# A change to a kernel

A Trainium2 kernel in Tile. Each change is traced through the code before it is run; then its result is given, and at the end why.

## The inputs

From the reference program:

~~~python
D_MODEL = 1024
BATCH = 1
SEQ = 256
DEPTH = 2
HEAD_DIM = 64
N_A_LAYERS = DEPTH // 2
N_B_LAYERS = DEPTH - N_A_LAYERS
DIFF_HEADS = D_MODEL // (2 * HEAD_DIM)
DIL_GROUPS = ((128, 1), (512, 4), (2048, 16))
N_GROUPS = len(DIL_GROUPS)
DIL_HEADS = D_MODEL // HEAD_DIM
D_FF = 4 * D_MODEL
ROPE_THETA = 10000.0
BLOCK = 128
LAM_STD = 0.1
EPS = 1e-6
kernel_name = 'yoco_diffattn_dilated_hybrid'
_drawn_inputs = setup_inputs
def setup_inputs(seed: int = 0) -> dict:
    key = jax.random.key(seed)
    ks = jax.random.split(key, 21)
    f32 = jnp.float32
    nA, nB, G, D = N_A_LAYERS, N_B_LAYERS, N_GROUPS, HEAD_DIM
    def w(k, shape, fan_in):
        return jax.random.normal(k, shape, f32) * (fan_in ** -0.5)
    def gain(k, shape):
        return 1.0 + 0.02 * jax.random.normal(k, shape, f32)
    return {
        'x': jax.random.normal(ks[0], (BATCH, SEQ, D_MODEL), f32),
        'a_norm': gain(ks[1], (nA, D_MODEL)),
        'a_w_qkv': w(ks[2], (nA, D_MODEL, 3 * D_MODEL), D_MODEL),
        'a_q_gain': gain(ks[3], (nA, D)),
        'a_k_gain': gain(ks[4], (nA, D)),
        'a_lam_q1': LAM_STD * jax.random.normal(ks[5], (nA, D), f32),
        'a_lam_k1': LAM_STD * jax.random.normal(ks[6], (nA, D), f32),
        'a_lam_q2': LAM_STD * jax.random.normal(ks[7], (nA, D), f32),
        'a_lam_k2': LAM_STD * jax.random.normal(ks[8], (nA, D), f32),
        'a_sub_gain': gain(ks[9], (nA, 2 * D)),
        'a_w_o': w(ks[10], (nA, D_MODEL, D_MODEL), D_MODEL),
        'kv_norm': gain(ks[11], (D_MODEL,)),
        'kv_w': w(ks[12], (D_MODEL, 2 * G * DIL_HEADS * D), D_MODEL),
        'kv_k_gain': gain(ks[13], (G, D)),
        'b_norm': gain(ks[14], (nB, D_MODEL)),
        'b_w_q': w(ks[15], (nB, D_MODEL, G * DIL_HEADS * D), D_MODEL),
        'b_q_gain': gain(ks[16], (nB, G, D)),
        'b_w_o': w(ks[17], (nB, DIL_HEADS * D, D_MODEL), DIL_HEADS * D),
        'm_norm': gain(ks[18], (DEPTH, D_MODEL)),
        'm_w_up': w(ks[19], (DEPTH, D_MODEL, D_FF), D_MODEL),
        'm_w_down': w(ks[20], (DEPTH, D_FF, D_MODEL), D_FF),
    }
def setup_inputs(seed=0):
    import zlib
    import numpy as np
    out = dict(_drawn_inputs(seed))
    spreads = {}
    factors = {'a_q_gain': 3.164,
     'a_k_gain': 4.032,
     'a_lam_q1': 8.0,
     'a_sub_gain': 3.535,
     'kv_norm': 8.0,
     'kv_k_gain': 8.0,
     'b_norm': 8.0,
     'b_q_gain': 8.0,
     'm_norm': 2.679}
    for name, (base, spread) in spreads.items():
        noise = np.random.default_rng([zlib.crc32(name.encode()), seed]).standard_normal(out[name].shape)
        drawn = base * np.exp(spread * noise) if base else spread * noise
        out[name] = __import__('jax').numpy.asarray(drawn.astype(out[name].dtype))
    for name, factor in factors.items():
        out[name] = (out[name] * factor).astype(out[name].dtype)
    return out
~~~

## The kernel

This version passes the check below.

~~~python
import math
from contextlib import ExitStack
import numpy as np
import concourse.bass as bass
import concourse.tile as tile
from concourse import mybir
from concourse._compat import with_exitstack
F32 = mybir.dt.float32
F32R = mybir.dt.float32r
AF = mybir.ActivationFunctionType
ALU = mybir.AluOpType
AX = mybir.AxisListType
P = 128
S = 256
NT = S // P
DM = 1024
KT = DM // P
HD = 64
NH = DM // HD
HP = NH // 2
G = 3
DILATION = (1, 4, 16)
SPAN = 128
DFF = 4 * DM
FC = 256
NFC = DFF // FC
EPS = 1e-6
NEG = -1.0e30
LAM_INIT = 0.8 - 0.6 * math.exp(-0.3 * 0)
WSLOT = 2048
ORDER = np.arange(S).reshape(HD, 2, 2).transpose(1, 0, 2).reshape(S)
WAIT_A = (2, 2, 4, 2, 3)
WAIT_B = (2, 2, 2, 2, 2, 3)
SUB = ((2, 0, 1), (3, 4, 5))
class Weights:
    def __init__(self, nc, pool, chunks, raws, halves):
        self.nc, self.pool, self.chunks, self.raws, self.halves = nc, pool, chunks, raws, halves
        self.raw, self.parts = {}, {}
        self.half = 0
        self.done = 0
        self.dma = 0
    def fetch_part(self, c, i):
        src, n = self.chunks[c]
        if i == 0:
            self.raw[c] = self.pool.tile([P, WSLOT], F32, name="raw", tag="raw")
        sl = slice(i * (n // 2), (i + 1) * (n // 2))
        self.nc.sync.dma_start(self.raw[c][:, sl], src[:, sl])
        self.dma = c + 1
    def fetch(self, stop=None):
        while self.dma < min(len(self.chunks) if stop is None else stop, self.half // 2 + self.raws):
            src, n = self.chunks[self.dma]
            t = self.pool.tile([P, WSLOT], F32, name="raw", tag="raw")
            self.nc.sync.dma_start(t[:, :n], src)
            self.raw[self.dma] = t
            self.dma += 1
    def split_half(self):
        c, i = divmod(self.half, 2)
        if c >= len(self.chunks) or self.half >= self.done + self.halves:
            return False
        hi = self.pool.tile([P, WSLOT // 2], F32R, name="whi", tag="whi", bufs=self.halves)
        lo = self.pool.tile([P, WSLOT // 2], F32R, name="wlo", tag="wlo", bufs=self.halves)
        self.parts[c, i] = hi, lo
        n = self.chunks[c][1] // 2
        raw = self.raw[c][:, i * n:(i + 1) * n]
        self.nc.scalar.activation(hi[:, :n], raw, AF.Copy)
        self.nc.vector.tensor_tensor(lo[:, :n], raw, hi[:, :n].bitcast(F32), op=ALU.subtract)
        self.half += 1
        self.fetch()
        return True
    def get(self, c, i):
        while self.half <= 2 * c + i:
            assert self.split_half()
        return self.parts[c, i]
    def release(self, c, i):
        self.done = 2 * c + i + 1
    def pump(self):
        for _ in range(2):
            if self.half < self.done + self.halves - 1:
                self.split_half()
@with_exitstack
def trunk(ctx, tc, a):
    nc = tc.nc
    const = ctx.enter_context(tc.tile_pool(name="const", bufs=1))
    wpool = ctx.enter_context(tc.tile_pool(name="wpool", bufs=3))
    hpool = ctx.enter_context(tc.tile_pool(name="hpool", bufs=1))
    small = ctx.enter_context(tc.tile_pool(name="small", bufs=6))
    wk = ctx.enter_context(tc.tile_pool(name="wk", bufs=2))
    banks = ctx.enter_context(tc.tile_pool(name="banks", bufs=8, space=bass.MemoryType.PSUM))
    def accum():
        return banks.tile([P, 512], F32, name="acc", tag="bank")
    def wps():
        return banks.tile([P, 512], F32, name="wps", tag="bank")
    chunks, at = [], {}
    def plan(key, src, n):
        at[key] = len(chunks)
        chunks.append((src, n))
    def plan_mlp(layer):
        for j in range(NFC + 1):
            if j < NFC:
                plan(("up", layer, j), a["wup"][layer, j], KT * FC)
            if j > 0:
                plan(("dn", layer, j - 1), a["wdn"][layer, j - 1], 2 * DM)
    for hd in range(KT):
        for i in range(2):
            plan(("A", hd, i), a["wA"][hd, i], 4 * 384)
    for i in range(4):
        plan(("oA", i), a["woA"][i], 2 * DM)
    plan_mlp(0)
    for hp in range(HP):
        for i in range(3):
            for j in range(2):
                plan(("B", hp, i, j), a["wB"][hp, i, j], 4 * 384)
    for i in range(4):
        plan(("oB", i), a["woB"][i], 2 * DM)
    plan_mlp(1)
    W = Weights(nc, wpool, chunks, raws=3, halves=5)
    x0 = hpool.tile([P, NT, DM], F32, name="x0", tag="hKh")
    xin = a["x"].rearrange("(t p) d -> p t d", p=P)
    ident = const.tile([P, P], F32, name="ident")
    nc.sync.dma_start(ident, a["ident"])
    gcol = const.tile([P, 5 * KT + 1], F32, name="gcol")
    nc.sync.dma_start(x0[:, :, 0:512], xin[:, :, 0:512])
    nc.sync.dma_start(gcol, a["gcol"])
    W.fetch_part(0, 0)
    nc.sync.dma_start(x0[:, :, 512:], xin[:, :, 512:])
    W.fetch_part(0, 1)
    gr = hpool.tile([P, 10, HD], F32, name="gr", tag="hKl")
    ghead = gr[:, 0:2, :]
    rope = gr[:, 2:6, :].rearrange("p (t c) d -> p t c d", t=NT)
    nc.sync.dma_start(ghead, a["ghead"][None, 0:2, :].to_broadcast([P, 2, HD]))
    nc.sync.dma_start(gr[:, 2:6, :], a["rope"][:, 0:4, :])
    W.fetch(2)
    mask = const.tile([P, 10, P], F32, name="mask")
    nc.sync.dma_start(mask, a["mask"].rearrange("p (b k) -> p b k", k=P))
    lamv = gr[:, 6:10, :].rearrange("p (a b) d -> p a b d", a=2)
    nc.sync.dma_start(lamv, a["lamv"][None, :, :, :].to_broadcast([P, 2, 2, HD]))
    W.fetch()
    x = const.tile([P, NT, DM], F32, name="x")
    half = const.tile([P, 8], F32, name="half")
    nc.gpsimd.memset(half, -0.5)
    warm = const.tile([P, 1], F32, name="warm")
    nc.scalar.activation(warm, half[:, 0:1], AF.Exp)
    tabA = hpool.tile([P, NT, 2, 4, HD], F32, name="tabA", tag="tabA")
    tabB = const.tile([P, 2, NT, 2, 5, HD], F32, name="tabB")
    def tables_A():
        for t in range(NT):
            for i in range(2):
                nc.gpsimd.tensor_tensor(
                    tabA[:, t, :, 2 * i:2 * i + 2, :], rope[:, t, :, None, :].to_broadcast([P, 2, 2, HD]),
                    ghead[:, None, i:i + 1, :].to_broadcast([P, 2, 2, HD]), op=ALU.mult)
    def tables_B(ghead, rope):
        for t in range(NT):
            for i in range(2):
                for e, g, n in ((0, 1, 2), (2, 0, 3)):
                    nc.gpsimd.tensor_tensor(
                        tabB[:, i, t, :, e:e + n, :], rope[:, t, :, None, :].to_broadcast([P, 2, n, HD]),
                        ghead[:, None, G * i + g:G * i + g + n, :].to_broadcast([P, 2, n, HD]), op=ALU.mult)
    nlam = const.tile([P, 1], F32, name="nlam")
    sgain = const.tile([P, 1], F32, name="sgain")
    def lambda_():
        lprod = wk.tile([P, 2, HD], F32, name="lprod", tag="T")
        nc.vector.tensor_tensor(lprod, lamv[:, :, 0, :], lamv[:, :, 1, :], op=ALU.mult)
        ls = const.tile([P, 4], F32, name="ls")
        nc.vector.reduce_sum(ls[:, 0:2], lprod, axis=AX.X)
        le = const.tile([P, 2], F32, name="le")
        nc.scalar.activation(le, ls[:, 0:2], AF.Exp)
        nc.vector.tensor_tensor(ls[:, 2:3], le[:, 1:2], le[:, 0:1], op=ALU.subtract)
        nc.vector.tensor_scalar(nlam, ls[:, 2:3], -LAM_INIT, None, op0=ALU.add)
        nc.vector.tensor_scalar(sgain, gcol[:, 5 * KT:5 * KT + 1], 1.0 - LAM_INIT, None, op0=ALU.mult)
    active = []
    def tick():
        W.pump()
        for ent in list(active):
            if ent[1] > 0:
                ent[1] -= 1
                continue
            try:
                ent[1] = next(ent[0]) - 1
            except StopIteration:
                active.remove(ent)
    def start(gen):
        ent = [gen, 0]
        active.append(ent)
        return ent
    def finish(ent):
        while ent in active:
            tick()
    def square_sums(ssx, x, n):
        for t in range(NT):
            junk = wk.tile([P, 768], F32, name="junk", tag="T")
            nc.scalar.activation(junk[:, :512], x[:, t, n * 512:(n + 1) * 512], AF.Square,
                                 accum_out=ssx[:, n * NT + t:n * NT + t + 1])
    def rms(ssx, name, square):
        ss = small.tile([P, 8], F32, name="ssum", tag="ssum")
        nc.vector.tensor_tensor(ss[:, :NT], ssx[:, 0:NT], ssx[:, NT:2 * NT], op=ALU.add)
        ms = small.tile([P, 8], F32, name="ms", tag="ms")
        nc.vector.tensor_scalar(ms[:, :NT], ss[:, :NT], 1.0 / DM, EPS, op0=ALU.mult, op1=ALU.add)
        r = const.tile([P, 2 * NT], F32, name=name)
        if square:
            nc.vector.reciprocal(r[:, :NT], ms[:, :NT])
        else:
            nc.gpsimd.tensor_tensor(r[:, :NT], ms[:, :NT], half[:, :NT], op=ALU.pow)
            nc.vector.tensor_scalar(r[:, NT:], ms[:, :NT], EPS, None, op0=ALU.mult)
        return [r[:, t:t + 1] for t in range(2 * NT)]
    def make_hT(x, n, outs):
        pss = []
        for q in range(2):
            ps = wps()
            for k in range(2):
                kt = 4 * n + 2 * q + k
                for t in range(NT):
                    nc.tensor.transpose(ps[:, k * S + t * P:k * S + (t + 1) * P],
                                        x[:, t, kt * P:(kt + 1) * P], ident)
            pss.append(ps)
        for gi, hi, lo in outs:
            for q in range(2):
                kts = [(k, 4 * n + 2 * q + k) for k in range(2)]
                for k, kt in kts:
                    g = gcol[:, gi * KT + kt:gi * KT + kt + 1]
                    nc.scalar.activation(hi[:, kt, :], pss[q][:, k * S:(k + 1) * S], AF.Copy, scale=g)
                for k, kt in kts:
                    g = gcol[:, gi * KT + kt:gi * KT + kt + 1]
                    nc.vector.scalar_tensor_tensor(lo[:, kt, :], pss[q][:, k * S:(k + 1) * S], g,
                                                   hi[:, kt, :].bitcast(F32), op0=ALU.mult, op1=ALU.subtract)
    def pair_tiles(tag):
        hi = hpool.tile([P, KT, S], F32R, name=f"{tag}h", tag=f"{tag}h")
        lo = hpool.tile([P, KT, S], F32R, name=f"{tag}l", tag=f"{tag}l")
        return hi, lo
    def gemm_half(pss, h, key, j, i, n):
        hh, hl = h
        wh, wl = W.get(at[(*key, j)], i)
        for t in range(NT):
            tok = slice(t * P, (t + 1) * P)
            ps = pss[t][:, :n]
            for k in range(2):
                kt = 4 * j + 2 * i + k
                c = slice(k * n, (k + 1) * n)
                nc.tensor.matmul(ps, hh[:, kt, tok], wh[:, c], start=kt == 0, stop=False)
                nc.tensor.matmul(ps, hh[:, kt, tok], wl[:, c], start=False, stop=False)
                nc.tensor.matmul(ps, hl[:, kt, tok], wh[:, c], start=False, stop=kt == KT - 1)
        W.release(at[(*key, j)], i)
    def gemm(h, key, n):
        pss = [accum() for _ in range(NT)]
        for j in range(2):
            for i in range(2):
                gemm_half(pss, h, key, j, i, n)
                if not (j == 1 and i == 1):
                    tick()
        return pss
    def windows(tab):
        return bass.AP(tensor=tab.tensor, offset=tab.offset, ap=[tab.ap[0], tab.ap[1], [2 * HD, 2], [1, 3 * HD]])
    def qk_rows(ps, nsub, eps, tab):
        n = nsub * HD
        sq = wk.tile([P, 384], F32, name="sq", tag="sq")
        nc.scalar.activation(sq[:, :n], ps[:, :n], AF.Square)
        T = wk.tile([P, 2, 384], F32, name="T", tag="T")
        nc.vector.tensor_tensor(T[:, :, :n].rearrange("p c (h d) -> p c h d", h=2),
                                ps[:, None, :n].to_broadcast([P, 2, n]).rearrange("p c (h d) -> p c h d", h=2),
                                tab, op=ALU.mult)
        ss = small.tile([P, 8], F32, name="ss", tag="ss")
        nc.vector.reduce_sum(ss[:, :nsub], sq[:, :n].rearrange("p (h d) -> p h d", d=HD), axis=AX.X)
        ms = small.tile([P, 8], F32, name="ms", tag="ms")
        nc.vector.tensor_scalar(ms[:, :nsub], ss[:, :nsub], 1.0 / HD, eps, op0=ALU.mult, op1=ALU.add)
        u = T[:, 0]
        t1 = T[:, 1, :n]
        swapped = bass.AP(tensor=t1.tensor, offset=t1.offset + HD // 2,
                          ap=[t1.ap[0], [HD, nsub], [-(HD // 2), 2], [1, HD // 2]])
        nc.gpsimd.tensor_tensor(
            u[:, :n].rearrange("p (h a d) -> p h a d", a=2, d=HD // 2),
            T[:, 0, :n].rearrange("p (h a d) -> p h a d", a=2, d=HD // 2), swapped, op=ALU.add)
        f = small.tile([P, 8], F32, name="f", tag="f")
        nc.gpsimd.tensor_tensor(f[:, :nsub], ms[:, :nsub], half[:, :nsub], op=ALU.pow)
        qn = wk.tile([P, 384], F32, name="qn", tag="qn", bufs=6)
        nc.gpsimd.tensor_tensor(
            qn[:, :n].rearrange("p (h d) -> p h d", d=HD), u[:, :n].rearrange("p (h d) -> p h d", d=HD),
            f[:, :nsub, None].to_broadcast([P, nsub, HD]), op=ALU.mult)
        return qn
    def split(out_hi, out_lo, ps):
        nc.scalar.activation(out_hi, ps, AF.Copy)
        nc.vector.tensor_tensor(out_lo, ps, out_hi.bitcast(F32), op=ALU.subtract)
    def scores(ps, qh, ql, kh, kl, rows, qs, ks):
        nc.tensor.matmul(ps, qh[rows, qs], kh[rows, ks], start=True, stop=False)
        nc.tensor.matmul(ps, qh[rows, qs], kl[rows, ks], start=False, stop=False)
        nc.tensor.matmul(ps, ql[rows, qs], kh[rows, ks], start=False, stop=True)
    def block(b):
        return slice(b * P, (b + 1) * P)
    KALL = slice(S, 2 * S)
    def masked(out, ps, m, init, mx):
        nc.vector.tensor_tensor_reduce(out, ps, m, 1.0, init, ALU.add, ALU.max, mx)
    def boundary(group, add, outs, ssx, first):
        for t in range(NT):
            group(t, 0)
            add(t, 0)
            tick()
        group(0, 1)
        add(0, 1)
        make_hT(x, 0, outs)
        square_sums(ssx, x, 0)
        group(1, 1)
        add(1, 1)
        first(0)
        make_hT(x, 1, outs)
        square_sums(ssx, x, 1)
        first(1)
    class OutProj:
        def __init__(self, key, oh, ol):
            self.key, self.oh, self.ol = key, oh, ol
            self.acc = [[accum() for _ in range(2)] for _ in range(NT)]
        def mm(self, kt, t, n):
            wh, wl = W.get(at[(self.key, kt // 2)], kt % 2)
            tok = slice(t * P, (t + 1) * P)
            c = slice(n * 512, (n + 1) * 512)
            ps = self.acc[t][n]
            nc.tensor.matmul(ps, self.oh[:, kt, tok], wh[:, c], start=kt == 0, stop=False)
            nc.tensor.matmul(ps, self.oh[:, kt, tok], wl[:, c], start=False, stop=False)
            nc.tensor.matmul(ps, self.ol[:, kt, tok], wh[:, c], start=False, stop=kt == KT - 1)
        def body(self, kt):
            for t in range(NT):
                for n in range(2):
                    self.mm(kt, t, n)
                tick()
            W.release(at[(self.key, kt // 2)], kt % 2)
        def group(self, t, n):
            for kt in range(KT - 2, KT):
                self.mm(kt, t, n)
            if t == 1 and n == 1:
                W.release(at[(self.key, 3)], 1)
        def add(self, t, n):
            xs = x[:, t, n * 512:(n + 1) * 512]
            nc.vector.tensor_tensor(xs, self.acc[t][n], xs, op=ALU.add)
    class Mlp:
        def __init__(self, layer, h):
            self.layer, self.h = layer, h
            self.ps = [None, None]
        def up_mm(self, j, f, kts):
            wh, wl = W.get(at[("up", self.layer, j)], f)
            o = self.ps[f]
            for kt in kts:
                c = slice(kt * P, (kt + 1) * P)
                nc.tensor.matmul(o, wh[:, c], self.h[0][:, kt, :], start=kt == 0, stop=False)
                nc.tensor.matmul(o, wh[:, c], self.h[1][:, kt, :], start=False, stop=False)
                nc.tensor.matmul(o, wl[:, c], self.h[0][:, kt, :], start=False, stop=kt == KT - 1)
        def relu2(self, srcs):
            rl = wk.tile([P, 512], F32, name="rl", tag="sm")
            for src, sl in srcs:
                nc.scalar.activation(rl[:, sl], src, AF.Relu)
            sq = wk.tile([P, 512], F32, name="usq", tag="T")
            nc.vector.tensor_tensor(sq, rl, rl, op=ALU.mult)
            uh = wk.tile([P, 512], F32R, name="uh", tag="ph")
            ul = wk.tile([P, 512], F32R, name="ul", tag="pl")
            split(uh, ul, sq)
            return uh, ul
        def first(self, i):
            if i == 0:
                self.ps = [wps()[:, :S], wps()[:, :S]]
            for f in range(2):
                self.up_mm(0, f, range(4 * i, 4 * i + 4))
                if i == 1:
                    W.release(at[("up", self.layer, 0)], f)
                tick()
            if i == 1:
                self.u = self.relu2([(self.ps[f], slice(f * S, (f + 1) * S)) for f in range(2)])
        def up(self, j):
            ps = wps()
            self.ps = [ps[:, f * S:(f + 1) * S] for f in range(2)]
            for f in range(2):
                self.up_mm(j, f, range(KT))
                W.release(at[("up", self.layer, j)], f)
                if f == 0:
                    tick()
            u = self.relu2([(ps, slice(0, 512))])
            tick()
            return u
        def down_mm(self, j, u, f, t, n):
            dh, dl = W.get(at[("dn", self.layer, j)], f)
            uh, ul = u
            tok = slice(f * S + t * P, f * S + (t + 1) * P)
            c = slice(n * 512, (n + 1) * 512)
            first, last = j == 0 and f == 0, j == NFC - 1 and f == 1
            ps = self.acc[t][n]
            nc.tensor.matmul(ps, uh[:, tok], dh[:, c], start=first, stop=False)
            nc.tensor.matmul(ps, uh[:, tok], dl[:, c], start=False, stop=False)
            nc.tensor.matmul(ps, ul[:, tok], dh[:, c], start=False, stop=last)
        def run(self, rr):
            self.rr = rr
            u = self.u
            self.acc = [[accum() for _ in range(2)] for _ in range(NT)]
            for j in range(1, NFC):
                nu = self.up(j)
                if j == NFC - 1:
                    self.tail = [u, nu]
                    return
                for f in range(2):
                    for t in range(NT):
                        for n in range(2):
                            self.down_mm(j - 1, u, f, t, n)
                    W.release(at[("dn", self.layer, j - 1)], f)
                    tick()
                u = nu
        def group(self, t, n):
            for i in range(2):
                for f in range(2):
                    self.down_mm(NFC - 2 + i, self.tail[i], f, t, n)
            if t == 1 and n == 1:
                W.release(at[("dn", self.layer, NFC - 1)], 1)
        def add(self, t, n):
            xs = x[:, t, n * 512:(n + 1) * 512]
            nc.vector.scalar_tensor_tensor(xs, self.acc[t][n], self.rr[t], xs, op0=ALU.mult, op1=ALU.add)
    def attn_A(hd, qr, kr, vt, oh, ol):
        yield WAIT_A[0]
        tp = wps()
        for i, (tiles, c) in enumerate(((qr, 0), (kr, P))):
            for t in range(NT):
                nc.tensor.transpose(tp[:, i * S + t * P:i * S + (t + 1) * P], tiles[t][:, c:c + P], ident)
        th = wk.tile([P, 512], F32R, name="th", tag="th")
        tl = wk.tile([P, 512], F32R, name="tl", tag="tl")
        split(th, tl, tp)
        yield WAIT_A[1]
        mx = small.tile([P, 4], F32, name="mx", tag="mx")
        den = small.tile([P, 2, 2], F32, name="den", tag="den")
        sm = wk.tile([P, 2, 3 * P], F32, name="smA", tag="sm")
        for c in range(2):
            rows = slice(c * HD, (c + 1) * HD)
            sc = wps()
            scores(sc[:, 0:S], th, tl, th, tl, rows, block(1), KALL)
            scores(sc[:, S:S + P], th, tl, th, tl, rows, block(0), slice(S, S + P))
            masked(sm[:, c, 0:S], sc[:, 0:S], mask[:, 8:10, :].rearrange("p b k -> p (b k)"),
                   -3e38, mx[:, 2 + c:3 + c])
            masked(sm[:, c, S:S + P], sc[:, S:S + P], mask[:, 9, :], -3e38, mx[:, c:c + 1])
        nm = small.tile([P, 4], F32, name="nm", tag="nm")
        nc.vector.tensor_scalar(nm, mx, -(HD ** -0.5), None, op0=ALU.mult)
        for c in range(2):
            for q, cols in ((1, slice(0, S)), (0, slice(S, S + P))):
                nc.scalar.activation(sm[:, c, cols], sm[:, c, cols], AF.Exp, bias=nm[:, 2 * q + c:2 * q + c + 1],
                                     scale=HD ** -0.5, accum_out=den[:, q, c:c + 1])
        cf = small.tile([P, 2, 2], F32, name="cf", tag="cf")
        nc.vector.reciprocal(cf[:, :, 0], den[:, :, 1])
        nc.vector.scalar_tensor_tensor(cf[:, :, 0], cf[:, :, 0], nlam, den[:, :, 0], op0=ALU.mult, op1=ALU.mult)
        nc.vector.scalar_tensor_tensor(cf[:, :, 1], den[:, :, 0], EPS, den[:, :, 0], op0=ALU.mult, op1=ALU.mult)
        for q, cols in ((1, slice(0, S)), (0, slice(S, S + P))):
            nc.vector.scalar_tensor_tensor(sm[:, 0, cols], sm[:, 1, cols], cf[:, q, 0:1], sm[:, 0, cols],
                                           op0=ALU.mult, op1=ALU.add)
        yield WAIT_A[2]
        pp = wps()
        for i in range(3):
            nc.tensor.transpose(pp[:, block(i)], sm[:, 0, block(i)], ident)
        ph = wk.tile([P, 3, P], F32R, name="phA", tag="ph")
        pl = wk.tile([P, 3, P], F32R, name="plA", tag="pl")
        with tc.high_priority(100):
            split(ph, pl, pp[:, :384].rearrange("p (b q) -> p b q", b=3))
        yield WAIT_A[3]
        po = wps()
        for q in range(2):
            o2 = po[:, q * 2 * P:(q + 1) * 2 * P]
            for j in range(q + 1):
                b = j if q else 2
                nc.tensor.matmul(o2, ph[:, b], vt[:, j], start=j == 0, stop=False)
                nc.tensor.matmul(o2, pl[:, b], vt[:, j], start=False, stop=j == q)
        pov = po.rearrange("p (q l d) -> p q l d", q=2, l=2)
        oc = wk.tile([P, 2, P], F32, name="oc", tag="sq")
        nc.scalar.activation(oc, pov[:, :, 1, :], AF.Copy)
        orow = wk.tile([P, 2, P], F32, name="orow", tag="oT")
        nc.vector.tensor_tensor(orow, pov[:, :, 0, :], oc, op=ALU.add)
        oss = small.tile([P, 2], F32, name="oss", tag="oss")
        for q in range(2):
            nc.scalar.activation(oc[:, q, :], orow[:, q, :], AF.Square, accum_out=oss[:, q:q + 1])
        ms = small.tile([P, 8], F32, name="ms", tag="ms")
        nc.vector.scalar_tensor_tensor(ms[:, :2], oss, 1.0 / P, cf[:, :, 1], op0=ALU.mult, op1=ALU.add)
        ors = small.tile([P, 2], F32, name="ors", tag="ors")
        nc.gpsimd.tensor_tensor(ors, ms[:, :2], half[:, :2], op=ALU.pow)
        for q in range(2):
            nc.scalar.activation(orow[:, q, :], orow[:, q, :], AF.Copy, scale=ors[:, q:q + 1])
        yield WAIT_A[4]
        pt = wps()
        for q in range(2):
            nc.tensor.transpose(pt[:, block(q)], orow[:, q, :], ident)
        ptv = pt[:, :S].rearrange("p (m h l) -> p h m l", h=2, l=2)
        for t in range(NT):
            o = oh[:, hd, block(t)].rearrange("p (m l) -> p m l", l=2)
            nc.scalar.activation(o, ptv[:, t], AF.Copy, scale=sgain)
            nc.vector.scalar_tensor_tensor(ol[:, hd, block(t)].rearrange("p (m l) -> p m l", l=2), ptv[:, t], sgain,
                                           o.bitcast(F32), op0=ALU.mult, op1=ALU.subtract)
    def attn_B(hp, qr, kr, vts, kd, oh, ol):
        def both(hh):
            tp = wps()
            for i, tiles in enumerate((qr, kr)):
                for t in range(NT):
                    c = 4 * hh * HD
                    nc.tensor.transpose(tp[:, i * S + t * P:i * S + (t + 1) * P], tiles[t][:, c:c + P], ident)
            q2 = wk.tile([P, 2, S], F32R, name="q2", tag="q2", bufs=1)
            nc.scalar.activation(q2[:, 0], tp[:, :S], AF.Copy)
            for g in range(2):
                rows = slice(g * HD, (g + 1) * HD)
                nc.scalar.activation(kd[rows, 0, :, g, :], tp[rows, S:].rearrange("p (b k) -> p b k", b=NT), AF.Copy)
            nc.vector.tensor_tensor(q2[:, 1], tp[:, :S], q2[:, 0].bitcast(F32), op=ALU.subtract)
            for g in range(2):
                rows = slice(g * HD, (g + 1) * HD)
                nc.vector.tensor_tensor(kd[rows, 1, :, g, :], tp[rows, S:].rearrange("p (b k) -> p b k", b=NT),
                                        kd[rows, 0, :, g, :].bitcast(F32), op=ALU.subtract)
            return q2
        yield WAIT_B[0]
        tp = wps()
        for i, tiles in enumerate((qr, kr)):
            for t in range(NT):
                nc.tensor.transpose(tp[:, i * S + t * P:i * S + (t + 1) * P], tiles[t][:, P:2 * P], ident)
        th = wk.tile([P, 512], F32R, name="th", tag="th")
        tl = wk.tile([P, 512], F32R, name="tl", tag="tl")
        split(th, tl, tp)
        q2 = both(0)
        yield WAIT_B[1]
        sms = []
        for hh in range(2):
            rows = slice(hh * HD, (hh + 1) * HD)
            mx = small.tile([P, 2], F32, name="mx", tag="mx")
            den = small.tile([P, 2], F32, name="den", tag="den")
            sm = wk.tile([P, 2, 4 * P], F32, name="sm", tag="sm")
            for b in range(2):
                sc = wps()
                scores(sc[:, 0:S], th, tl, th, tl, rows, block(b), KALL)
                s2 = sc[:, S:]
                nc.tensor.matmul(s2, q2[:, 0, block(b)], kd[:, 0, b].rearrange("p g k -> p (g k)"),
                                 start=True, stop=False)
                nc.tensor.matmul(s2, q2[:, 0, block(b)], kd[:, 1, b].rearrange("p g k -> p (g k)"),
                                 start=False, stop=False)
                nc.tensor.matmul(s2, q2[:, 1, block(b)], kd[:, 0, b].rearrange("p g k -> p (g k)"),
                                 start=False, stop=True)
                masked(sm[:, b, :], sc, mask[:, 4 * b:4 * b + 4, :].rearrange("p b k -> p (b k)"),
                       -3e38, mx[:, b:b + 1])
            if hh == 0:
                q2 = both(1)
            nm = small.tile([P, 2], F32, name="nm", tag="nm")
            nc.vector.tensor_scalar(nm, mx, -(HD ** -0.5), None, op0=ALU.mult)
            for b in range(2):
                nc.scalar.activation(sm[:, b, :], sm[:, b, :], AF.Exp, bias=nm[:, b:b + 1], scale=HD ** -0.5,
                                     accum_out=den[:, b:b + 1])
            rd = small.tile([P, 2], F32, name="rd", tag="rd")
            nc.vector.reciprocal(rd, den)
            for b in range(2):
                nc.scalar.activation(sm[:, b, :], sm[:, b, :], AF.Copy, scale=rd[:, b:b + 1])
            sms.append(sm)
            yield WAIT_B[2 + hh]
        oT = wk.tile([P, S], F32, name="oT", tag="oT")
        for hh in range(2):
            rows = slice(hh * HD, (hh + 1) * HD)
            ph = wk.tile([P, 2, 4, P], F32R, name="ph", tag="ph")
            pl = wk.tile([P, 2, 4, P], F32R, name="pl", tag="pl")
            for b in range(2):
                pp = wps()
                for i in range(4):
                    nc.tensor.transpose(pp[:, block(i)], sms[hh][:, b, block(i)], ident)
                with tc.high_priority(100):
                    split(ph[:, b], pl[:, b], pp.rearrange("p (i q) -> p i q", i=4))
            yield WAIT_B[4 + hh]
            po = wps()
            pv = po[:, :S].rearrange("p (b q) -> p b q", b=2)
            lhs = [[vts[j][:, SUB[hh][g]].rearrange("p l d -> p (l d)") for j in range(NT)] for g in range(G)]
            steps = [(pv, lhs[0][0], lambda p: p[:, :, 0, :])]
            for g in (1, 2):
                for b in range(2):
                    steps.append((po[:, block(b)], lhs[g][b], lambda p, b=b, g=g: p[:, b, 1 + g, :]))
            steps.append((pv, lhs[0][1], lambda p: p[:, :, 1, :]))
            for i, (o, l, f) in enumerate(steps):
                nc.tensor.matmul(o, l, f(ph), start=i == 0, stop=False, skip_group_check=True)
                nc.tensor.matmul(o, l, f(pl), start=False, stop=i == len(steps) - 1, skip_group_check=True)
            ot = wk.tile([P, S], F32, name="ot", tag="sq")
            nc.scalar.activation(ot[rows, :], po[HD:2 * HD, :S], AF.Copy)
            nc.vector.tensor_tensor(oT[rows, :], po[0:HD, :S], ot[rows, :], op=ALU.add)
        split(oh[:, hp, :], ol[:, hp, :], oT)
    h = pair_tiles("hT")
    ssx = small.tile([P, 4], F32, name="ssx", tag="ssx")
    make_hT(x0, 0, [(0, *h)])
    W.get(0, 0)
    make_hT(x0, 1, [(0, *h)])
    W.get(0, 1)
    square_sums(ssx, x0, 0)
    square_sums(ssx, x0, 1)
    ra = rms(ssx, "rA", False)
    tables_A()
    oh, ol = pair_tiles("oT")
    gens = []
    for hd in range(KT):
        vt = wk.tile([P, NT, 2, P], F32R, name="v", tag="v", bufs=3)
        qns = []
        pss = gemm(h, ("A", hd), 384)
        for t in range(NT):
            ps = pss[t]
            qns.append(qk_rows(ps, 4, ra[NT + t], tabA[:, t].rearrange("p c (h g) d -> p c h (g d)", h=2)))
            nc.scalar.activation(vt[:, t, 0, :], ps[:, 256:384], AF.Copy, scale=ra[t])
            nc.vector.scalar_tensor_tensor(vt[:, t, 1, :], ps[:, 256:384], ra[t],
                                           vt[:, t, 0, :].bitcast(F32), op0=ALU.mult, op1=ALU.subtract)
        tick()
        if hd == 0:
            nc.sync.dma_start(x, a["xp"].rearrange("(t p) d -> p t d", p=P))
            lambda_()
        gens.append(start(attn_A(hd, qns, qns, vt, oh, ol)))
    op = OutProj("oA", oh, ol)
    for kt in range(KT - 2):
        finish(gens[kt])
        op.body(kt)
    for kt in range(KT - 2, KT):
        finish(gens[kt])
    h = pair_tiles("hT")
    ssx = small.tile([P, 4], F32, name="ssx", tag="ssx")
    mlp = Mlp(0, h)
    boundary(op.group, op.add, [(1, *h)], ssx, mlp.first)
    gr = hpool.tile([P, 10, HD], F32, name="grB", tag="oTh")
    nc.sync.dma_start(gr[:, 0:6, :], a["ghead"][None, 2:8, :].to_broadcast([P, 6, HD]))
    nc.sync.dma_start(gr[:, 6:10, :], a["rope"][:, 4:8, :])
    tables_B(gr[:, 0:6, :], gr[:, 6:10, :].rearrange("p (t c) d -> p t c d", t=NT))
    kd = hpool.tile([P, 2, NT, 2, P], F32R, name="kd", tag="tabA")
    nc.gpsimd.memset(kd.bitcast(F32), 0.0)
    mlp.run(rms(ssx, "rM0", True))
    hq = pair_tiles("hT")
    hk = pair_tiles("hK")
    ssx = small.tile([P, 4], F32, name="ssx", tag="ssx")
    acc0 = []
    def first_B(i):
        if i == 0:
            acc0.extend([accum(), accum()])
        for j in range(2):
            gemm_half(acc0, hq, ("B", 0, 0), i, j, 384)
            if not (i == 1 and j == 1):
                tick()
    boundary(mlp.group, mlp.add, [(3, *hq), (2, *hk)], ssx, first_B)
    rb = rms(ssx, "rB", False)
    oh, ol = pair_tiles("oT")
    gens = []
    for hp in range(HP):
        rows = [[None] * NT, [None] * NT]
        vts = []
        for i, hx in ((0, hq), (1, hk), (2, hk)):
            pss = acc0 if hp == 0 and i == 0 else gemm(hx, ("B", hp, i), 384)
            for t in range(NT):
                ps = pss[t]
                if i < 2:
                    rows[i][t] = qk_rows(ps, 2 * G, rb[NT + t], windows(tabB[:, i, t]))
                else:
                    vt = wk.tile([P, 2 * G, 2, HD], F32R, name="v", tag="v", bufs=3)
                    psv = ps[:, :384].rearrange("p (g d) -> p g d", d=HD)
                    nc.scalar.activation(vt[:, :, 0, :], psv, AF.Copy, scale=rb[t])
                    nc.vector.scalar_tensor_tensor(vt[:, :, 1, :], psv, rb[t], vt[:, :, 0, :].bitcast(F32),
                                                   op0=ALU.mult, op1=ALU.subtract)
                    vts.append(vt)
            tick()
        gens.append(start(attn_B(hp, rows[0], rows[1], vts, kd, oh, ol)))
    op = OutProj("oB", oh, ol)
    for kt in range(KT - 2):
        finish(gens[kt])
        op.body(kt)
    for kt in range(KT - 2, KT):
        finish(gens[kt])
    h = pair_tiles("hT")
    ssx = small.tile([P, 4], F32, name="ssx", tag="ssx")
    mlp = Mlp(1, h)
    boundary(op.group, op.add, [(4, *h)], ssx, mlp.first)
    mlp.run(rms(ssx, "rM1", True))
    out = a["out"].rearrange("(t p) d -> p t d", p=P)
    for t in range(NT):
        for n in range(2):
            mlp.group(t, n)
            mlp.add(t, n)
            nc.sync.dma_start(out[:, t, n * 512:(n + 1) * 512], x[:, t, n * 512:(n + 1) * 512])
def _consts():
    f32 = np.float32
    inv = f32(1.0) / (f32(10000.0) ** (np.arange(0, HD, 2, dtype=f32) / f32(HD)))
    ang = np.arange(S, dtype=f32)[:, None] * inv[None, :]
    c, s = np.cos(ang), np.sin(ang)
    rope = np.stack([np.concatenate([c, c], 1), np.concatenate([s, -s], 1)], 1)
    rope = np.stack([rope.reshape(NT, P, 2, HD), rope[ORDER].reshape(NT, P, 2, HD)])
    rope = np.ascontiguousarray(rope.transpose(2, 0, 1, 3, 4)).reshape(P, 8, HD).astype(f32)
    d = ORDER[:, None] - ORDER[None, :]
    m = [np.where((d >= 0) & (d % r == 0) & (d <= SPAN * r), 0.0, NEG).astype(f32) for r in DILATION]
    tok = np.arange(S)
    causal = np.where(tok[P:, None] >= tok[None, :], 0.0, NEG).astype(f32)
    mask = []
    for b in range(NT):
        blk = slice(b * P, (b + 1) * P)
        mask += [m[0][blk], m[1][blk, blk], m[2][blk, blk]]
    mask = np.concatenate(mask + [causal], axis=1)
    return {"ident": np.eye(P, dtype=f32), "rope": rope, "mask": np.ascontiguousarray(mask)}
def _layout(i):
    a = dict(_consts())
    a["x"] = np.asarray(i["x"])[0]
    a["xp"] = a["x"][ORDER]
    def col(g):
        return np.asarray(g).reshape(KT, P).T
    a["gcol"] = np.concatenate(
        [col(i["a_norm"][0]), col(i["m_norm"][0]), col(i["kv_norm"]), col(i["b_norm"][0]), col(i["m_norm"][1]),
         np.asarray(i["a_sub_gain"][0])[:, None]], axis=1)
    a["ghead"] = np.concatenate(
        [np.asarray(i["a_q_gain"]), np.asarray(i["a_k_gain"]), np.asarray(i["b_q_gain"])[0],
         np.asarray(i["kv_k_gain"])], axis=0)
    a["lamv"] = np.stack([np.stack([i["a_lam_q1"][0], i["a_lam_k1"][0]]),
                          np.stack([i["a_lam_q2"][0], i["a_lam_k2"][0]])])
    w = np.asarray(i["a_w_qkv"])[0].reshape(2, 4, P, 3, KT, P)
    a["wA"] = w.transpose(4, 0, 2, 1, 3, 5).reshape(KT, 2, P, 4 * 384)
    def kt2(w):
        return np.asarray(w).reshape(4, 2, P, DM).transpose(0, 2, 1, 3).reshape(4, P, 2 * DM)
    a["woA"] = kt2(i["a_w_o"][0])
    a["woB"] = kt2(i["b_w_o"][0])
    def heads(w):
        w = np.asarray(w).reshape(2, 4, P, G, HP, 2, HD).transpose(4, 0, 2, 1, 5, 3, 6)
        order = sorted((SUB[h][g], h, g) for h in range(2) for g in range(G))
        return np.stack([w[:, :, :, :, h, g] for _, h, g in order], axis=4).reshape(HP, 2, P, 4 * 384)
    kv = np.asarray(i["kv_w"])
    a["wB"] = np.stack([heads(i["b_w_q"][0]), heads(kv[:, :G * DM]), heads(kv[:, G * DM:])], axis=1)
    up = np.asarray(i["m_w_up"]).reshape(2, KT, P, NFC, FC // P, P)
    a["wup"] = up.transpose(0, 3, 2, 4, 1, 5).reshape(2, NFC, P, KT * FC)
    dn = np.asarray(i["m_w_down"]).reshape(2, NFC, 2, P, DM)
    a["wdn"] = dn.transpose(0, 1, 3, 2, 4).reshape(2, NFC, P, 2 * DM)
    return {k: np.ascontiguousarray(v) for k, v in a.items()}
def kernel(**inputs):
    import concourse.bacc as bacc
    from concourse.bass_utils import run_bass_kernel_spmd
    arrays = _layout(inputs)
    nc = bacc.Bacc("TRN2", target_bir_lowering=False, num_devices=1)
    aps = {n: nc.dram_tensor(f"in_{n}", v.shape, mybir.dt.from_np(v.dtype), kind="ExternalInput").ap()
           for n, v in arrays.items()}
    aps["out"] = nc.dram_tensor("out_x", (S, DM), F32, kind="ExternalOutput").ap()
    with tile.TileContext(nc) as tc:
        trunk(tc, aps)
    r = run_bass_kernel_spmd(nc, [{f"in_{n}": v for n, v in arrays.items()}], core_ids=[0])
    out = np.empty((1, S, DM), np.float32)
    out[0, ORDER] = r.results[0]["out_x"]
    return out
~~~

## The check

Each version is built for the chip and then run in the instruction-level simulator with its race detector on. The run must end, and the outputs must be finite and agree with the reference within bounds. A version can fail by a data race, a semaphore race, a deadlock, NaN or inf, wrong values, a read of memory that it has not written, or a refusal by the build. The simulator fills memory that was never written with NaN and refuses most reads of bytes that still belong to an earlier tile. Tile gives a tile its slot at its first write; tiles of one tag take their slots in the order in which the code first writes them, while other ready work may be reordered; a deadlock over slots is found when the kernel is built.

## Change 1, to the kernel above

~~~diff
--- before.py
+++ after.py
@@ -31,7 +31,7 @@
 ORDER = np.arange(S).reshape(HD, 2, 2).transpose(1, 0, 2).reshape(S)
 WAIT_A = (2, 2, 4, 2, 3)
 WAIT_B = (2, 2, 2, 2, 2, 3)
-SUB = ((2, 0, 1), (3, 4, 5))
+SUB = ((2, 0, 4), (3, 1, 5))
 class Weights:
     def __init__(self, nc, pool, chunks, raws, halves):
         self.nc, self.pool, self.chunks, self.raws, self.halves = nc, pool, chunks, raws, halves
@@ -140,21 +140,20 @@
     nc.gpsimd.memset(half, -0.5)
     warm = const.tile([P, 1], F32, name="warm")
     nc.scalar.activation(warm, half[:, 0:1], AF.Exp)
-    tabA = hpool.tile([P, NT, 2, 4, HD], F32, name="tabA", tag="tabA")
-    tabB = const.tile([P, 2, NT, 2, 5, HD], F32, name="tabB")
+    tabA = hpool.tile([P, NT, 2, 4, HD], F32, name="tabA", tag="tab")
     def tables_A():
         for t in range(NT):
             for i in range(2):
                 nc.gpsimd.tensor_tensor(
                     tabA[:, t, :, 2 * i:2 * i + 2, :], rope[:, t, :, None, :].to_broadcast([P, 2, 2, HD]),
                     ghead[:, None, i:i + 1, :].to_broadcast([P, 2, 2, HD]), op=ALU.mult)
-    def tables_B(ghead, rope):
+    def tables_B(tabB, ghead, rope):
         for t in range(NT):
             for i in range(2):
-                for e, g, n in ((0, 1, 2), (2, 0, 3)):
+                for e, g, n in ((0, 1, 2), (2, 0, 1), (3, 2, 2)):
                     nc.gpsimd.tensor_tensor(
                         tabB[:, i, t, :, e:e + n, :], rope[:, t, :, None, :].to_broadcast([P, 2, n, HD]),
-                        ghead[:, None, G * i + g:G * i + g + n, :].to_broadcast([P, 2, n, HD]), op=ALU.mult)
+                        ghead[:, None, G * i + g:G * i + g + 1, :].to_broadcast([P, 2, n, HD]), op=ALU.mult)
     nlam = const.tile([P, 1], F32, name="nlam")
     sgain = const.tile([P, 1], F32, name="sgain")
     def lambda_():
@@ -278,10 +277,20 @@
     def split(out_hi, out_lo, ps):
         nc.scalar.activation(out_hi, ps, AF.Copy)
         nc.vector.tensor_tensor(out_lo, ps, out_hi.bitcast(F32), op=ALU.subtract)
-    def scores(ps, qh, ql, kh, kl, rows, qs, ks):
-        nc.tensor.matmul(ps, qh[rows, qs], kh[rows, ks], start=True, stop=False)
-        nc.tensor.matmul(ps, qh[rows, qs], kl[rows, ks], start=False, stop=False)
-        nc.tensor.matmul(ps, ql[rows, qs], kh[rows, ks], start=False, stop=True)
+    HALVES = [slice(c * HD, (c + 1) * HD) for c in range(2)]
+    def scores2(pss, t, qs, ks):
+        for i, (q, k) in enumerate(((1, 0), (0, 1), (0, 0))):
+            for rows, ps in zip(HALVES, pss):
+                nc.tensor.matmul(ps, t[q][rows, qs], t[k][rows, ks], start=i == 0, stop=i == 2)
+    def qk_T(qr, kr, c):
+        tp = wps()
+        for i, tiles in enumerate((qr, kr)):
+            for t in range(NT):
+                nc.tensor.transpose(tp[:, i * S + t * P:i * S + (t + 1) * P], tiles[t][:, c[i]:c[i] + P], ident)
+        th = wk.tile([P, 512], F32R, name="th", tag="th", bufs=4)
+        tl = wk.tile([P, 512], F32R, name="tl", tag="tl", bufs=4)
+        split(th, tl, tp)
+        return th, tl
     def block(b):
         return slice(b * P, (b + 1) * P)
     KALL = slice(S, 2 * S)
@@ -408,22 +417,16 @@
             nc.vector.scalar_tensor_tensor(xs, self.acc[t][n], self.rr[t], xs, op0=ALU.mult, op1=ALU.add)
     def attn_A(hd, qr, kr, vt, oh, ol):
         yield WAIT_A[0]
-        tp = wps()
-        for i, (tiles, c) in enumerate(((qr, 0), (kr, P))):
-            for t in range(NT):
-                nc.tensor.transpose(tp[:, i * S + t * P:i * S + (t + 1) * P], tiles[t][:, c:c + P], ident)
-        th = wk.tile([P, 512], F32R, name="th", tag="th")
-        tl = wk.tile([P, 512], F32R, name="tl", tag="tl")
-        split(th, tl, tp)
+        T = qk_T(qr, kr, (0, P))
         yield WAIT_A[1]
         mx = small.tile([P, 4], F32, name="mx", tag="mx")
         den = small.tile([P, 2, 2], F32, name="den", tag="den")
         sm = wk.tile([P, 2, 3 * P], F32, name="smA", tag="sm")
+        scs = [wps(), wps()]
+        scores2([sc[:, 0:S] for sc in scs], T, block(1), KALL)
+        scores2([sc[:, S:S + P] for sc in scs], T, block(0), slice(S, S + P))
         for c in range(2):
-            rows = slice(c * HD, (c + 1) * HD)
-            sc = wps()
-            scores(sc[:, 0:S], th, tl, th, tl, rows, block(1), KALL)
-            scores(sc[:, S:S + P], th, tl, th, tl, rows, block(0), slice(S, S + P))
+            sc = scs[c]
             masked(sm[:, c, 0:S], sc[:, 0:S], mask[:, 8:10, :].rearrange("p b k -> p (b k)"),
                    -3e38, mx[:, 2 + c:3 + c])
             masked(sm[:, c, S:S + P], sc[:, S:S + P], mask[:, 9, :], -3e38, mx[:, c:c + 1])
@@ -480,56 +483,27 @@
             nc.scalar.activation(o, ptv[:, t], AF.Copy, scale=sgain)
             nc.vector.scalar_tensor_tensor(ol[:, hd, block(t)].rearrange("p (m l) -> p m l", l=2), ptv[:, t], sgain,
                                            o.bitcast(F32), op0=ALU.mult, op1=ALU.subtract)
-    def attn_B(hp, qr, kr, vts, kd, oh, ol):
-        def both(hh):
-            tp = wps()
-            for i, tiles in enumerate((qr, kr)):
-                for t in range(NT):
-                    c = 4 * hh * HD
-                    nc.tensor.transpose(tp[:, i * S + t * P:i * S + (t + 1) * P], tiles[t][:, c:c + P], ident)
-            q2 = wk.tile([P, 2, S], F32R, name="q2", tag="q2", bufs=1)
-            nc.scalar.activation(q2[:, 0], tp[:, :S], AF.Copy)
-            for g in range(2):
-                rows = slice(g * HD, (g + 1) * HD)
-                nc.scalar.activation(kd[rows, 0, :, g, :], tp[rows, S:].rearrange("p (b k) -> p b k", b=NT), AF.Copy)
-            nc.vector.tensor_tensor(q2[:, 1], tp[:, :S], q2[:, 0].bitcast(F32), op=ALU.subtract)
-            for g in range(2):
-                rows = slice(g * HD, (g + 1) * HD)
-                nc.vector.tensor_tensor(kd[rows, 1, :, g, :], tp[rows, S:].rearrange("p (b k) -> p b k", b=NT),
-                                        kd[rows, 0, :, g, :].bitcast(F32), op=ALU.subtract)
-            return q2
+    def attn_B(hp, qr, kr, vts, oh, ol):
         yield WAIT_B[0]
-        tp = wps()
-        for i, tiles in enumerate((qr, kr)):
-            for t in range(NT):
-                nc.tensor.transpose(tp[:, i * S + t * P:i * S + (t + 1) * P], tiles[t][:, P:2 * P], ident)
-        th = wk.tile([P, 512], F32R, name="th", tag="th")
-        tl = wk.tile([P, 512], F32R, name="tl", tag="tl")
-        split(th, tl, tp)
-        q2 = both(0)
+        T0, T1, T2 = [qk_T(qr, kr, (c, c)) for c in (P, 0, 2 * P)]
         yield WAIT_B[1]
-        sms = []
+        mxs = [small.tile([P, 2], F32, name="mx", tag="mx") for _ in range(2)]
+        sms = [wk.tile([P, 2, 4 * P], F32, name="sm", tag="sm") for _ in range(2)]
+        for b in range(2):
+            own = slice(S + b * P, S + (b + 1) * P)
+            scs = [wps(), wps()]
+            scores2([sc[:, 0:S] for sc in scs], T0, block(b), KALL)
+            scores2([sc[:, S:S + P] for sc in scs], T1, block(b), own)
+            scores2([sc[:, S + P:] for sc in scs], T2, block(b), own)
+            for hh in range(2):
+                masked(sms[hh][:, b, :], scs[hh], mask[:, 4 * b:4 * b + 4, :].rearrange("p b k -> p (b k)"),
+                       -3e38, mxs[hh][:, b:b + 1])
+            yield WAIT_B[2 + b]
         for hh in range(2):
-            rows = slice(hh * HD, (hh + 1) * HD)
-            mx = small.tile([P, 2], F32, name="mx", tag="mx")
+            sm = sms[hh]
             den = small.tile([P, 2], F32, name="den", tag="den")
-            sm = wk.tile([P, 2, 4 * P], F32, name="sm", tag="sm")
-            for b in range(2):
-                sc = wps()
-                scores(sc[:, 0:S], th, tl, th, tl, rows, block(b), KALL)
-                s2 = sc[:, S:]
-                nc.tensor.matmul(s2, q2[:, 0, block(b)], kd[:, 0, b].rearrange("p g k -> p (g k)"),
-                                 start=True, stop=False)
-                nc.tensor.matmul(s2, q2[:, 0, block(b)], kd[:, 1, b].rearrange("p g k -> p (g k)"),
-                                 start=False, stop=False)
-                nc.tensor.matmul(s2, q2[:, 1, block(b)], kd[:, 0, b].rearrange("p g k -> p (g k)"),
-                                 start=False, stop=True)
-                masked(sm[:, b, :], sc, mask[:, 4 * b:4 * b + 4, :].rearrange("p b k -> p (b k)"),
-                       -3e38, mx[:, b:b + 1])
-            if hh == 0:
-                q2 = both(1)
             nm = small.tile([P, 2], F32, name="nm", tag="nm")
-            nc.vector.tensor_scalar(nm, mx, -(HD ** -0.5), None, op0=ALU.mult)
+            nc.vector.tensor_scalar(nm, mxs[hh], -(HD ** -0.5), None, op0=ALU.mult)
             for b in range(2):
                 nc.scalar.activation(sm[:, b, :], sm[:, b, :], AF.Exp, bias=nm[:, b:b + 1], scale=HD ** -0.5,
                                      accum_out=den[:, b:b + 1])
@@ -537,8 +511,7 @@
             nc.vector.reciprocal(rd, den)
             for b in range(2):
                 nc.scalar.activation(sm[:, b, :], sm[:, b, :], AF.Copy, scale=rd[:, b:b + 1])
-            sms.append(sm)
-            yield WAIT_B[2 + hh]
+        yield WAIT_B[2]
         oT = wk.tile([P, S], F32, name="oT", tag="oT")
         for hh in range(2):
             rows = slice(hh * HD, (hh + 1) * HD)
@@ -606,9 +579,8 @@
     gr = hpool.tile([P, 10, HD], F32, name="grB", tag="oTh")
     nc.sync.dma_start(gr[:, 0:6, :], a["ghead"][None, 2:8, :].to_broadcast([P, 6, HD]))
     nc.sync.dma_start(gr[:, 6:10, :], a["rope"][:, 4:8, :])
-    tables_B(gr[:, 0:6, :], gr[:, 6:10, :].rearrange("p (t c) d -> p t c d", t=NT))
-    kd = hpool.tile([P, 2, NT, 2, P], F32R, name="kd", tag="tabA")
-    nc.gpsimd.memset(kd.bitcast(F32), 0.0)
+    tabB = hpool.tile([P, 2, NT, 2, 5, HD], F32, name="tabB", tag="tab")
+    tables_B(tabB, gr[:, 0:6, :], gr[:, 6:10, :].rearrange("p (t c) d -> p t c d", t=NT))
     mlp.run(rms(ssx, "rM0", True))
     hq = pair_tiles("hT")
     hk = pair_tiles("hK")
@@ -642,7 +614,7 @@
                                                    op0=ALU.mult, op1=ALU.subtract)
                     vts.append(vt)
             tick()
-        gens.append(start(attn_B(hp, rows[0], rows[1], vts, kd, oh, ol)))
+        gens.append(start(attn_B(hp, rows[0], rows[1], vts, oh, ol)))
     op = OutProj("oB", oh, ol)
     for kt in range(KT - 2):
         finish(gens[kt])
~~~

### Trace

1. Hunks in order.
- `SUB` becomes ((2,0,4),(3,1,5)): column order of `wB`, index into `vts`.
- `tabA` moves to tag "tab"; the const `tabB` goes; `tables_B` takes new (e,g,n) triples and a one-row gain slice.
- `scores` becomes `scores2` (two row halves, two PSUM tiles); `qk_T` allocates "th"/"tl" with `bufs=4`.
- `attn_A` uses both; two `wps()` banks are taken together.
- `attn_B` loses `both`, `q2`, `kd`; gains T0, T1, T2, `mxs`; `sms` is now allocated up front; exp comes after both b trips of both heads.
- `yield WAIT_B[2 + hh]` moves into the b loop; one extra `yield WAIT_B[2]`.
- `tabB` is created in `hpool`, tag "tab"; the `kd` memset goes.

2. Column order. Sorting (SUB[h][g],h,g) gives positions 0:(h0,g1), 1:(h1,g1), 2:(h0,g0), 3:(h1,g0), 4:(h0,g2), 5:(h1,g2). Gain groups by position are 1,1,0,0,2,2. `windows` reads entries 0,1,2 for positions 0-2 and entries 2,3,4 for positions 3-5. `tables_B` writes (0,1,2): entries 0,1 = group 1; (2,0,1): entry 2 = group 0; (3,2,2): entries 3,4 = group 2. Window 0 yields 1,1,0 and window 1 yields 0,2,2, which match. All five entries are written for each t and i.

3. Score layout in B. `c in (P, 0, 2 * P)` picks positions 2,3 (group 0), 0,1 (group 1), 4,5 (group 2), head 0 in rows 0:64 and head 1 in rows 64:128. For b=1: `own` = 384:512, the keys of tile 1. `sc` columns 0:256, 256:384, 384:512 meet mask blocks 4..7 = m0 (two blocks), m1, m2. Every column of `scs[hh]` is written before `masked`. `lhs` indexes `vts[j][:, SUB[hh][g]]` in the same order, and `p[:, b, 1 + g, :]` is group g. In A, `(0, P)` reproduces the old columns. The three products are lo·hi, hi·lo, hi·hi: the old set, reordered.

4. PSUM in `scores2`. Can a `start` clear an open group? Each call runs i=0..2 to `stop` before the next call starts in the same bank; the Trainium skill, "PSUM — Partial Sum Buffer", states that the first matmul clears bits and not data, so finished columns survive. The same page warns against two row tiles writing one bank; here half 0 goes to `scs[0]` and half 1 to `scs[1]`, separate tiles. Both operands start at partition 0 or 64 together.

5. Tag "tab". The slot grows from 4096 to 5120 bytes; the last `tabA` reader is `qk_rows` at hd=7, long before `tables_B` writes. Space per partition: const −5120, "tab" +1024, "q2" −2048, "th"/"tl" +2×2×2048 = +8192; net +2048 bytes. Small growth; the margin to the limit is not formed here. The removed `kd` was read only by removed lines.

6. Generator timing. A `yield n` resumes n ticks later. `start` follows tick s; the first `next` is at s+1. New `attn_B`, relative to s: 3 transposes; 5 scores b=0 (first write of both `sms`); 7 scores b=1; 9 exp; 11 `pp` for hh=0 (last read of `sms[0]`); 13 PV hh=0 and `pp` for hh=1 (last read of `sms[1]`); 16 PV hh=1, end. The old version ended at 14 with `pp` hh=1 at 11. A head pair takes 12 ticks (three gemms of 3 plus 1 each); hp=0 takes 10, as i=0 uses `acc0`. So generator k+1 runs at k's time minus 12, after k in `active`.

7. Tag "sm", 2 slots. Generator k+1 writes its `sms` at k's 17; k's last read is at 13. No wait on later code. `rl` of `Mlp` comes after `finish(gens[7])`. Tags "mx", "den", "nm", "rd" have 6 slots and at most 2 tiles each per generator.

8. Tags "th"/"tl", 4 slots, three tiles per generator: k+1's second tile takes k's T0 slot at 15, last read at 7. Tag "qn", 6 slots: k's four tiles are read at 3; k+1's Q rows come at 3-4 into the two other slots, its K rows after tick 7 into k's Q slots. Both close on earlier readers.

9. Tag "v", `bufs=3`, two tiles per head pair. Numbered in write order: head pair k writes tiles 2k and 2k+1. Tile 2k+2 needs 2k−1 released; tile 2k+3 needs tile 2k released. Where are they written? In the i=2 trip: `gemm` gives ticks 9, 10, 11 of k's clock, then `vt` for t=0 and t=1 is written, then tick 12. Tile 2k is `vts[0]` of generator k, read by `lhs[0][0]` at 13 and again at 16. The old version had its last read at 14, also after the write at 11.5, and it passes. So a write that waits on later-written code is tolerated: the copy into tile 2k+3 is held, and the scheduler runs the PV matmuls first. What decides is whether those matmuls depend on something queued behind the held copy.

10. What sits behind the held copy? Its `pss[1]` stays live, one "bank" slot. Bank tiles are first written in code order, eight slots. Number the held bank 0 and count tiles first written up to the `po` that frees `vts[0]`; eight or more means a tile needs slot 0.
Old: tick 9: two `pp` (1, 2); tick 11: `po` hh=0 (3), two `pp` (4, 5); tick 12 nothing; gemm of k+2 takes 2 `accum()` (6, 7); no generator step at 13; at 14 `po` hh=1 is number 8. That is eight, yet the old version passes.
New: tick 11: two `pp` (1, 2); tick 12 nothing; 2 `accum()` (3, 4); tick 13: `po` hh=0 (5), two `pp` (6, 7); tick 15: k+1's three `tp` (8, 9, 10); tick 16: `po` hh=1 (11). With one bank held seven remain, and slots come from a free pool: 1, 2 and 5, 6, 7 are freed by their copies, 8-10 by `split`, 3 and 4 by `qk_rows`. The count alone closes no cycle over banks.

11. Other tags between 11.5 and 16. Do `tp` 8-10 free? `qk_T` reads k+1's `qn` rows, already written; "th" slots are free per step 8. Banks 3, 4: `qk_rows` of k+2 needs "qn" slots of k's K rows (free), "T", and "sq" (2 slots): order is `ot` hh=0 at 13, two `sq` at 15.5, `ot` hh=1 at 16; each is released by its immediate reader. "ph"/"pl" (2 slots): hh=0 at 11, hh=1 at 13, the previous generator's pair released at its 16 = 4. "oT": 2 slots, one per generator. Weight halves: the V gemm's matmuls do not wait on the held copy, so "whi"/"wlo" release. The next "v" write, 2k+4, comes at 23.5. No dependency of the tick-16 matmuls passes through tile 2k+3.

12. Tail. `OutProj` holds four banks while generator 7 runs; `finish(gens[6])` and `finish(gens[7])` precede `boundary`, and `op.body(kt)` follows `finish(gens[kt])`. For k=6: tile 15's bank is held while four accumulators are first written in `op.body(0)` after s7, leaving three: `po`, `pp`, `tp` each free on their immediate readers, and `scs` pairs start at 17, after the release. Three suffice. In A, the pair `scs` plus four accumulators is six of eight.

13. Weighing. Indices, gains, masks and accumulation groups agree (steps 2-4); every new read has a writer. Two risks remain possible, neither shown: space (+2048 bytes) and the longer hold on tag "v". The riskiest new access is the interleaved row-half matmul, closed by `scs = [wps(), wps()]`. The forecast is a pass.

Verdict before the run: it passes the check (chance of passing: 72 in 100).

### Result

The version passed the check. It also gave the right result on a Trainium2 chip.

## Why change 1 passed

A near version failed with a data race:

~~~text
PsumBankConflict: PSUM bank conflict (core 0): PE WRITE(wps_3938) and the earlier PE WRITE(wps_3938) both use PSUM bank 4, partitions 0-31, and nothing orders them: the earlier instruction is PE instruction #2124 and engine PE is only synchronized with PE instructions through #2088. PSUM collision: two Tensor Engine matmuls from different row tiles (stationary operands at SBUF partitions 64 and 0, tiling mode 64x128) write the same PSUM bank quadrant (partitions 0-127 and 0-127) without ordering. The PE array runs different row tiles of one tiling mode concurrently; on trn2 this is NRT error 1004 (PSUM_COLLISION) at 4 or more fp32 columns per matmul and silently wrong sums at 1-2 columns.
[cut]
~~~

From that version to this one (the hunks that bear on the fault; 2 others are left out):

~~~diff
--- before.py
+++ after.py
@@ -32,5 +32,5 @@
 WAIT_A = (2, 2, 4, 2, 3)
 WAIT_B = (2, 2, 2, 2, 2, 3)
-SUB = ((2, 0, 1), (3, 4, 5))
+SUB = ((2, 0, 4), (3, 1, 5))
 class Weights:
     def __init__(self, nc, pool, chunks, raws, halves):
@@ -279,7 +279,7 @@
         nc.vector.tensor_tensor(out_lo, ps, out_hi.bitcast(F32), op=ALU.subtract)
     HALVES = [slice(c * HD, (c + 1) * HD) for c in range(2)]
-    def scores2(pss, ts, qs, ks):
+    def scores2(pss, t, qs, ks):
         for i, (q, k) in enumerate(((1, 0), (0, 1), (0, 0))):
-            for rows, ps, t in zip(HALVES, pss, ts):
+            for rows, ps in zip(HALVES, pss):
                 nc.tensor.matmul(ps, t[q][rows, qs], t[k][rows, ks], start=i == 0, stop=i == 2)
     def qk_T(qr, kr, c):
@@ -493,8 +493,7 @@
             own = slice(S + b * P, S + (b + 1) * P)
             scs = [wps(), wps()]
-            g1, g2 = slice(S, S + P), slice(S + P, S + 2 * P)
-            scores2([sc[:, 0:S] for sc in scs], (T0, T0), block(b), KALL)
-            scores2([scs[0][:, g1], scs[1][:, g2]], (T1, T2), block(b), own)
-            scores2([scs[1][:, g1], scs[0][:, g2]], (T2, T1), block(b), own)
+            scores2([sc[:, 0:S] for sc in scs], T0, block(b), KALL)
+            scores2([sc[:, S:S + P] for sc in scs], T1, block(b), own)
+            scores2([sc[:, S + P:] for sc in scs], T2, block(b), own)
             for hh in range(2):
                 masked(sms[hh][:, b, :], scs[hh], mask[:, 4 * b:4 * b + 4, :].rearrange("p b k -> p (b k)"),
~~~

The risk lay in `scores2`, which alternates matmuls on rows 0:64 and rows 64:128, two row tiles of the PE array. The message and the Trainium skill, "PSUM — Partial Sum Buffer", give the same rule: different row tiles of one tiling mode must not write one bank quadrant unordered.

The guard is `scs = [wps(), wps()]` with every call passing `for sc in scs` in order. `zip(HALVES, pss)` then sends rows 0:64 always to `scs[0]` and rows 64:128 always to `scs[1]`. `SUB = ((2, 0, 4), (3, 1, 5))` permits this: each of T0, T1, T2 holds one group, head 0 in rows 0:64 and head 1 in rows 64:128.

The near version kept `((2, 0, 1), (3, 4, 5))`, so T1 held groups 1 and 2 of head 0 and T2 those of head 1, and the banks were crossed. `scores2([scs[0][:, g1], scs[1][:, g2]], ...)` ends with rows 64:128 into `scs[1]`; `scores2([scs[1][:, g1], scs[0][:, g2]], ...)` begins with rows 0:64 into `scs[1]`. Each of the two tiles thus receives both row halves, and the message names one such tile: `wps_3938`, bank 4, "stationary operands at SBUF partitions 64 and 0". Disjoint columns g1 and g2 did not help. No chip run of the near version is shown; this version gave the right result on the chip.

The trace in hindsight. Step 4 decided it: each row half keeps its own PSUM tile. Two steps hold false numbers. Step 5, "grows from 4096 to 5120 bytes" and "const −5120": `tabB` is 2×2×2×5×64×4 = 10240 bytes, so const −10240 and "tab" +6144; the net +2048 stands. Step 6, "hp=0 takes 10": the loop gives 1+4+4 = 9 ticks; no later step used it. Step 9's "is tolerated" was inferred from the older kernel passing, not from a printed line, and steps 10-12 leaned on it. Step 10's rule "eight or more means a tile needs slot 0" is also false: the count reaches 11 and the version passes, since, as the same step then says, freed slots serve again. The build settles both open doubts: the space fits, and the longer hold on tag "v" closes no cycle.

To carry over. When a change interleaves matmuls whose operands start at different SBUF partitions (rows 0:64 and 64:128), list the PSUM tile each half writes across all consecutive calls. A tile that receives both halves in one bank quadrant and one tiling mode, with nothing ordering the two writes, collides even on disjoint columns.
